# Two-layer network trunk mixing RWKV, LRU and HGRN branches between feed-forward blocks

A Trainium2 kernel in raw Bass, and a series of changes to it. Each change is traced through the code, then its result is given.

Each engine runs its own program with a loop over `L = 2` layers, on 320 token columns held in shared on-chip buffers. The Sync engine streams weight blocks into the two `raw` buffers, and the PE multiplies them into two pairs of `dps` banks, counted by `block_done`; the Scalar and Vector engines read each pair out and release it through `pair_free`. The mixers, among them four HGRN heads per layer, use the four `mx` banks and many views over a few scratch buffers such as `xs`, `dd` and `ho`. Order between engines comes only from semaphores, most of them with counts that grow by layer and head; on the Vector engine itself, `fence()` separates dependent instructions.

## The inputs

The reference program's inputs, by name, type and shape:

~~~text
x_prompt: float32 [1, 256, 1024]
x_sample: float32 [8, 8, 1024]
state_rwkv: float32 [2, 8, 8, 64, 64]
state_shift: float32 [2, 8, 1792]
state_lru: float32 [2, 8, 512]
state_conv: float32 [2, 8, 3, 512]
state_hgrn: float32 [2, 8, 4, 128, 128]
ffn1_pre_g: float32 [2, 1024]
ffn1_post_g: float32 [2, 1024]
ffn1_wg: float32 [2, 1024, 2816]
ffn1_wu: float32 [2, 1024, 2816]
ffn1_wd: float32 [2, 2816, 1024]
mix_pre_g: float32 [2, 1024]
mix_post_g: float32 [2, 1024]
w_in: float32 [2, 1024, 7936]
rwkv_mu: float32 [2, 1792]
rwkv_w0: float32 [2, 512]
rwkv_w2: float32 [2, 64, 512]
rwkv_a0: float32 [2, 512]
rwkv_a2: float32 [2, 64, 512]
rwkv_g2: float32 [2, 128, 512]
rwkv_k_k: float32 [2, 512]
rwkv_k_a: float32 [2, 512]
rwkv_r_k: float32 [2, 8, 64]
rwkv_ln_g: float32 [2, 512]
rwkv_ln_b: float32 [2, 512]
lru_conv_w: float32 [2, 4, 512]
lru_conv_b: float32 [2, 512]
lru_wa: float32 [2, 8, 64, 64]
lru_ba: float32 [2, 512]
lru_wx: float32 [2, 8, 64, 64]
lru_bx: float32 [2, 512]
lru_lam: float32 [2, 512]
hgrn_lb_logits: float32 [2, 512]
hgrn_norm_g: float32 [2, 512]
proj_a: float32 [2, 512, 1024]
proj_b: float32 [2, 512, 1024]
proj_c: float32 [2, 512, 1024]
w_out: float32 [2, 1024, 1024]
ffn2_pre_g: float32 [2, 1024]
ffn2_post_g: float32 [2, 1024]
ffn2_wg: float32 [2, 1024, 2816]
ffn2_wu: float32 [2, 1024, 2816]
ffn2_wd: float32 [2, 2816, 1024]
~~~

## The kernel

This version passes the check below. Parts that the changes do not touch are left out, as marked.

~~~python
from contextlib import ExitStack
import numpy as np
import concourse.bass as bass
from concourse import mybir
F32 = mybir.dt.float32
F32R = mybir.dt.float32r
U32 = mybir.dt.uint32
ALU = mybir.AluOpType
ACT = mybir.ActivationFunctionType
AX = mybir.AxisListType
P = 128
D = 1024
KD = D // P
L = 2
TP = 256
NB = 8
TS = 8
T = TP + NB * TS
DFF = 2816
KF = DFF // P
CH = 64
NCH = T // CH
HP = 4
BLK = 2048
EPS = 1e-6
GN_EPS = 64e-5
EM05 = float(np.exp(-0.5))
B_F1, B_A, B_B, B_C, B_G0, B_G1, B_PROJ, B_OUT, B_F2, NBLK = 0, 34, 42, 46, 54, 58, 66, 72, 76, 110
NFF = 2 * (B_A - B_F1)
Q_F1, Q_A, Q_B, Q_C, Q_G0, Q_G1, Q_PROJ, Q_OUT, Q_F2, NPAIR = 0, 26, 34, 38, 46, 50, 58, 70, 74, 100
PARAMS = [("ffn1_pre_g", 8), ("ffn1_post_g", 8), ("mix_pre_g", 8), ("mix_post_g", 8), ("ffn2_pre_g", 8),
# ... lines 32 to 34 left out
PCOL = {}
# ... lines 36 to 39 left out
NPARAM = _n
# ... lines 41 to 66 left out
CONST_AT = constants()[1]
NCONST = sum(w for _, w in CONST_AT.values())
def trunk(nc, xT, wstream, smallw, params, logits, consts, st_shift, st_rwkv, st_lru, st_conv, st_hgrn,
          yT, o_shift, o_rwkv, o_lru, o_conv, o_hgrn):
    ctx = ExitStack()
    with ctx:
        def sb(name, *shape):
            return ctx.enter_context(nc.sbuf_tensor(name, [P, *shape], F32))
        def shared(name, *shape, views=()):
            with ExitStack() as before:
                split = [before.enter_context(nc.sbuf_tensor(n, [P, *s], F32R)) for n, s in views]
            return sb(name, *shape), *split
        def sem(name):
            return ctx.enter_context(nc.semaphore(name))
        cst = sb("cst", NCONST)
        def const(name, *shape):
            a, w = CONST_AT[name]
            v = cst[:, a:a + w]
            return v.rearrange("p (a b) -> p a b", a=shape[0]) if shape else v
# ... lines 86 to 102 left out
        E = sb("E", 5, NCH, P)
        YE = sb("YE", NCH, P)
# ... lines 105 to 117 left out
        ssn = sb("ssn", NB, CH)
        hs = sb("hs", NB, P)
        hsn = sb("hsn", NB, P)
        shift_in = sb("shift_in", 14, NB)
# ... lines 122 to 128 left out
        gs, h32 = ov[:, 60:62, :], ov[:, 62:64, :]
        gate, pbc, oa, lo = ov[:, 0:24, :], ov[:, 24:48, :], ov[:, 48:52, :], ov[:, 52:64, :]
        ob, oc = pbc[:, 0:4, :], pbc[:, 8:12, :]
        pa = gate[:, 0:14, :]
        logd, cum, cumm, kk0, kp, bb, gam, igam, gamm = (gate[:, 14 + i, :] for i in range(9))
        xs, dd = pair[:, 0:3, :], pair[:, 3:6, :]
        kksq, rkr, nrm = (dd[:, i, :] for i in range(3))
        sqf = sq[:, :, :].rearrange("p a t -> p (a t)")
        hof = ho[:, :, :].rearrange("p a t -> p (a t)")
        def chunks(v):
            return v.rearrange("p (c s) -> p c s", c=NCH)
        abq = sqf.rearrange("p (c k s) -> p c k s", c=NCH, k=4)
        ao = [chunks(hof[:, 640 * i:640 * (i + 1)]) for i in range(2)]
        tinv, tinvt = chunks(hof[:, 1280:1920]), chunks(hof[:, 1920:2560])
        y_, ysq = (zs[:, :, :].rearrange("p c s -> p (c s)")[:, i * T:(i + 1) * T] for i in range(2))
        dev, sd = (ktok[:, :, :].rearrange("p c s -> p (c s)")[:, i * T:(i + 1) * T] for i in range(2))
        rsd = btok[:, :, :].rearrange("p c s -> p (c s)")[:, 0:T]
        def streams(v):
            return v.rearrange("p (b v) -> p b v", b=NB)
        ub = streams(zs[:, :, :].rearrange("p c s -> p (c s)")[:, 0:512])
        vb, tmpb = streams(hof[:, 0:512]), streams(hof[:, 640:1152])
        hq, hf, hk = xs[:, 0, :], xs[:, 1, :], xs[:, 2, :]
        pre, suf, gzs = dd[:, 0, :], dd[:, 1, :], dd[:, 2, :]
        qp, ks, att, sgq, sgf, sgz, osb, osq = (ho[:, i, :] for i in range(8))
        qps = qp, zs[:, :, :].rearrange("p c s -> p (c s)")[:, T:2 * T]
        kss = ks, ktok[:, :, :].rearrange("p c s -> p (c s)")[:, T:2 * T]
        vt3 = sqf[:, 0:384].rearrange("p (c v) -> p c v", c=3)
        kt3 = sqf[:, 384:768].rearrange("p (c v) -> p c v", c=3)
        hvb = streams(sqf[:, 768:1792])
        hst = sqf[:, 1792:2048].rearrange("p (b v) -> p b v", b=2)
        hv = ktok[:, :, :].rearrange("p c s -> p (c s)")[:, 0:T]
        hrt = zs[:, :, :].rearrange("p c s -> p (c s)")[:, 0:T]
        hrs = btok[:, :, :].rearrange("p c s -> p (c s)")[:, 0:T]
        XPW = 3 + TP + NB * (3 + TS)
        xp = pair[:, :, :].rearrange("p a t -> p (a t)")[:, 0:4 * XPW].rearrange("p (k n) -> p k n", k=4)
        xc, lr, li, la = sq[:, 0:4, :], sq[:, 4:8, :], ho[:, 0:4, :], ho[:, 4:8, :]
        lth, lb_, lge = lo[:, 0:4, :], lo[:, 4:8, :], lo[:, 8:12, :]
        merged = pbc[:, 12:20, :]
        dps = ctx.enter_context(nc.psum_tensor("dps", [P, 4, 512], F32))
        mx = ctx.enter_context(nc.psum_tensor("mx", [P, 4, 512], F32))
        mx01 = mx[:, 0:2, :].rearrange("p b n -> p (b n)")
        mx23 = mx[:, 2:4, :].rearrange("p b n -> p (b n)")
        names = """const_loaded lg_loaded x_loaded prm_loaded prm_ready sw_loaded shift_loaded lru_loaded ss_loaded hs_loaded
        block_done proj_half x_new sq_ready hi_ready lo_ready uf_ready uh_ready sum_done rt_ready u_ready silu_ready h_ready
        lgexp_in lgexp_out zero_ready eps_ready pa_ready pbc_ready lora_in_ready lora_act_ready lora_done lora_ready
        kk0_ready kksq_ready kn_done norm_ready rkr_ready rk_done cum_ready cumm_ready gam_ready ve_ready
        e_ready abq_done abq_ready tok_done tok_ready ao_ready z_done z_ready pt_done t_ready
# ... lines 176 to 179 left out
        lru_out_ready lru_stored
        hsig_ready hq_ready att_done qk_ready ht_done ht_ready hkt_ready hst1_done hst1_ready
        hb_ready hst_done o_done osq_ready om_done osd_ready oc_ready hs_stored hsn_ready
        merged_ready y_stored shift_free lru_free ss_free hs_free""".split()
        S = {n: sem(n) for n in names}
        w_loaded = [sem("w_loaded0"), sem("w_loaded1")]
        pair_free = [sem("pair_free0"), sem("pair_free1")]
        def pcol(name, i, n=1):
            a = PCOL[name]
            return prm[:, a + i:a + i + n] if isinstance(i, int) else prm[:, bass.ds(i + a, n)]
        def tiles_at(t, i, n):
            return t[:, i:i + n, :] if isinstance(i, int) else t[:, bass.ds(i, n), :]
        def tile_at(t, i):
            return t[:, i, :] if isinstance(i, int) else t[:, bass.ds(i, 1), :].rearrange("p a t -> p (a t)")
        def wait_block(eng, l, j):
            eng.wait_ge(S["block_done"], l * NBLK + (j + 3))
        def wait_apart(eng, name, value):
            value = eng.to_reg(value)
            eng.wait_ge(S["const_loaded"], 16)
            eng.wait_ge(S[name], value)
# ... lines 200 to 204 left out
            def load(l, i, b, s):
                sp.dma_start(raw[s][:, :], wstream[bass.ds(l * NBLK + i * 2 + (b + s), 1), :, :]
                             .rearrange("a p n -> (a p) n")).then_inc(w_loaded[s], 16)
# ... lines 208 to 229 left out
            def lay(t, l):
                return t[bass.ds(l, 1)]
# ... lines 232 to 282 left out
        def _(pe):
            pe.sem_inc(S["block_done"], 2)
            pe.wait_ge(S["const_loaded"], 16)
            def block_in(l, half, s):
                pe.wait_ge(w_loaded[s], (l * (NBLK // 2) + half) * 16 + 16)
            def pair_wait(l, qhalf, s):
                pe.wait_ge(pair_free[s], l * (NPAIR // 2) + qhalf + 1)
            def tiles(s, kt, width, src, half, cols=(0, 1), col0=0, fresh=None):
                w = raw[s][:, 0:kt * width].rearrange("p (k n) -> p k n", k=kt)
                for c in cols:
                    for k in range(kt):
                        if fresh and c == 0 and k % 2 == 0:
                            u_wait(*fresh, k)
                        m = pe.matmul(dps[:, 2 * half + c, 0:T], w[:, k, (col0 + c) * P:(col0 + c + 1) * P],
                                      src[:, k, :], start=k == 0, stop=k == kt - 1, skip_group_check=True)
                return m
            def norm_sum(l, idx, turns=range(4)):
                for j in turns:
                    pe.wait_ge(S["sq_ready"], l * 24 + (4 * idx + j + 1))
                    for k in (2 * j, 2 * j + 1):
                        m = pe.matmul(mx[:, 3, 0:T], ones, sq[:, k, :], start=k == 0, stop=k == KD - 1,
                                      skip_group_check=True)
                    if j == 3:
                        m.then_inc(S["sum_done"], 1)
            def u_wait(l, n, k):
                pe.wait_ge(S["u_ready"], l * 12 + (4 * n + k // 2 + 1))
            def dense(l, b, q, turns, n_in=None):
                with pe.Fori(0, turns) as i:
                    for s in range(2):
                        block_in(l, i + b // 2, s)
                        pair_wait(l, i + q // 2, s)
                        tiles(s, KD, 256, u, s, fresh=None if n_in is None or s else (l, n_in))\
                            .then_inc(S["block_done"], 1)
# ... lines 316 to 326 left out
            def ffn(l, b, q, f):
                def split_in(i, j):
                    pe.wait_ge(S["lo_ready"], l * NFF + i * 2 + (B_A * f + j + 3))
# ... lines 330 to 336 left out
                for j in range(12):
                    half, part = j // 3, j % 3
                    pe.wait_ge(S["lo_ready"], l * NFF + (B_A * f + KF + j + 3))
                    if part == 0:
                        pair_wait(l, (q + KF + half) // 2, half % 2)
                    pe.wait_ge(S["h_ready"], l * 22 + (11 * f + 1 + (4, 8, 11)[part]))
                    split_tiles(j % 2, 8 if part < 2 else 6, hfh, hfl, half % 2, first=part == 0, last=part == 2,
                                k0=8 * part).then_inc(S["block_done"], 1)
                    if j in (4, 7, 10):
                        norm_sum(l, 4 * f + 1, (j // 3 - 1,))
                norm_sum(l, 4 * f + 1, (3,))
            def key_sums(l, p):
                n = l * HP + p
                pe.wait_ge(S["kksq_ready"], n + 1)
                pe.matmul(mx[:, 3, 0:T], blk, kksq, start=True, stop=True).then_inc(S["kn_done"], 1)
                pe.wait_ge(S["rkr_ready"], n + 1)
                pe.matmul(mx[:, 1, 0:T], blk, rkr, start=True, stop=True).then_inc(S["rk_done"], 1)
            def attention(l, p, chunks_):
                n = l * HP + p
                for c in chunks_:
                    if c >= 2:
                        pe.wait_ge(S["abq_ready"], n * 5 + (c - 1))
                    pe.matmul(mx[:, c % 2, 0:256], E[:, 2, c, :], E[:, 0:2, c, :], start=True, stop=True,
                              skip_group_check=True)
                    pe.matmul(mx[:, c % 2, 256:512], E[:, 3, c, :], E[:, 0:2, c, :], start=False, stop=True,
                              skip_group_check=True).then_inc(S["abq_done"], 1)
            def rwkv_pair(l, p, more):
                n = l * HP + p
                def filler(f):
                    s, c = f // 2, f % 2
                    if c == 0:
                        block_in(l, p + B_C // 2, s)
                        pair_wait(l, p + Q_C // 2, s)
                    m = tiles(s, KD, 256, u, s, cols=(c,))
                    if c == 1:
                        m.then_inc(S["block_done"], 1)
# ... lines 373 to 413 left out
                for c in range(NCH - 1):
                    pe.matmul(mx[:, 0, 0:CH], abq[:, c, 2, :], vtok[:, c, :], start=True, stop=c == 0)\
                        .then_inc(S["p_done"], 1) if c == 0 else \
                        pe.matmul(mx[:, 0, 0:CH], abq[:, c, 2, :], vtok[:, c, :], start=True, stop=False)
                    if c > 0:
# ... lines 419 to 468 left out
            def hgrn_head(l, p):
                n = l * 4 + p
                SPAN = [(0, P), (P, 2 * P), (2 * P, T)]
                def filler(f):
                    s, c = f // 2, f % 2
                    if c == 0:
                        block_in(l, p + B_G1 // 2, s)
                        pair_wait(l, p + Q_G1 // 2, s)
                    m = tiles(s, KD, 256, u, s, cols=(c,))
                    if c == 1:
                        m.then_inc(S["block_done"], 1)
                pe.wait_ge(S["oc_ready"], n + 1)
                pe.wait_ge(S["hsig_ready"], n + 1)
                for c, (a, b) in enumerate(SPAN):
                    m = pe.transpose(mx[0:b - a, 2, c * P:(c + 1) * P], hv[:, a:b], ident)
                m.then_inc(S["ht_done"], 1)
                filler(0)
                pe.wait_ge(S["hq_ready"], n + 1)
                for a, b in SPAN:
                    m = pe.matmul(mx[0:b - a, 0, a:b], hk[:, a:b], hq[:, a:b], start=True, stop=True)
                m.then_inc(S["att_done"], 1)
                for li in range(7):
                    pe.wait_ge(S["qk_ready"], n * 7 + (li + 1))
                    for a, b in SPAN if li < 3 else SPAN[:2]:
                        m = pe.matmul(mx[0:b - a, (li + 1) % 2, a:b], kss[li % 2][:, a:b], qps[li % 2][:, a:b], start=True, stop=True)
                    m.then_inc(S["att_done"], 1)
                pe.wait_ge(S["hkt_ready"], n + 1)
                for c, (a, b) in enumerate(SPAN):
                    m = pe.transpose(mx[0:b - a, 3, c * P:(c + 1) * P], kss[1][:, a:b], ident)
                m.then_inc(S["ht_done"], 1)
                filler(1)
                pe.wait_ge(S["ht_ready"], n * 2 + 2)
                pe.matmul(mx[:, 2, 0:P], kt3[:, 0, :], vt3[:, 0, :], start=True, stop=True)
                pe.matmul(mx[:, 2, P:2 * P], kt3[:, 1, :], vt3[:, 1, :], start=True, stop=True)\
                    .then_inc(S["hst1_done"], 1)
                pe.wait_ge(S["hb_ready"], n + 1)
                for j in range(2):
                    m = pe.matmul(mx[:, j, :], kt3[0:CH, 2, :], hvb[0:CH, 4 * j:4 * j + 4, :], start=True, stop=True)
                m.then_inc(S["hst_done"], 1)
                pe.wait_ge(S["hst1_ready"], n + 1)
                pe.wait_ge(S["hs_loaded"], n * 16 + 16)
                pe.matmul(mx[:, 3, 0:P], vt3[:, 0, :], att[:, 0:P], start=True, stop=True)
                pe.matmul(mx[:, 3, P:2 * P], vt3[:, 1, :], att[:, P:2 * P], start=True, stop=False)
                pe.matmul(mx[:, 3, P:2 * P], hst[:, 0, :], qps[1][:, P:2 * P], start=False, stop=True)
                pe.matmul(mx[:, 3, 2 * P:T], vt3[0:CH, 2, :], att[0:CH, 2 * P:T], start=True, stop=False)
                for b in range(NB):
                    t0 = TP + b * TS
                    m = pe.matmul(mx[:, 3, t0:t0 + TS], hs[:, b, :], qps[1][:, t0:t0 + TS], start=False, stop=b == NB - 1)
                m.then_inc(S["o_done"], 1)
                pe.wait_ge(S["osq_ready"], n + 1)
                pe.matmul(mx[:, 2, 0:T], ones, osq, start=True, stop=True).then_inc(S["om_done"], 1)
                filler(2)
                filler(3)
            with pe.Fori(0, L) as l:
                ffn(l, B_F1, Q_F1, 0)
                norm_sum(l, 2)
                dense(l, B_A, Q_A, 3, n_in=1)
                for s in range(2):
                    block_in(l, B_A // 2 + 3, s)
                    pair_wait(l, Q_A // 2 + 3, s)
                    tiles(s, KD, P, u, s, cols=(0,)).then_inc(S["block_done"], 1)
                dense(l, B_B, Q_B, 1)
                pe.wait_ge(S["sw_loaded"], l * 16 + 16)
                pe.wait_ge(S["lora_act_ready"], l + 1)
                for kind in range(3):
                    if kind:
                        pe.wait_ge(S["lora_ready"], l * 3 + kind)
                    a, b, which = ((0, CH, 0), (CH, P, 0), (0, P, 1))[kind]
                    src = kp if kind == 2 else bb
                    for j in range(4):
                        m = pe.matmul(mx[:, j, 0:T], sw[a:b, which, j * P:(j + 1) * P], src[a:b, :], start=True, stop=True)
# ... lines 540 to 544 left out
                with pe.Fori(0, HP - 1) as p:
                    rwkv_pair(l, p, True)
                rwkv_pair(l, HP - 1, False)
                dense(l, B_G0, Q_G0, 1)
                pe.wait_ge(S["xc_ready"], l + 1)
                for kind in range(2):
# ... lines 551 to 554 left out
                    m.then_inc(S["lg_done"], 1)
                dense(l, B_G0 + 2, Q_G0 + 2, 1)
                with pe.Fori(0, 4) as p:
                    hgrn_head(l, p)
                pe.wait_ge(S["ob_ready"], l + 1)
                pe.wait_ge(S["oc_ready"], l * 4 + 5)
                for br, src in enumerate((oa, ob, oc)):
                    for s in range(2):
                        block_in(l, B_PROJ // 2 + br, s)
                        for half in range(2):
                            pair_wait(l, (Q_PROJ + 4 * br + 2 * s) // 2, half)
                            m = tiles(s, 4, 512, src, half, col0=2 * half)
                            m.then_inc(S["block_done"] if half else S["proj_half"], 1)
                wait_apart(pe, "merged_ready", l + 1)
                for j in range(4):
# ... lines 570 to 577 left out
        def _(act):
            def fn(out, in_, f, **kw):
                return nc.scalar.activation(out, in_, f, **kw)
# ... lines 581 to 586 left out
            def root(l, idx):
                act.wait_ge(S["sum_done"], l * 6 + (idx + 1))
                fn(rt[:, :], mx[:, 3, 0:T], ACT.Sqrt, scale=1.0 / D, bias=epst[:, 0:1]).then_inc(S["rt_ready"], 1)
            def norm(l, idx):
                for j in range(4):
                    act.wait_ge(S["x_new"], l * 12 + (4 * (idx // 2) + j + 1))
                    fn(sq[:, 2 * j:2 * j + 2, :], x[:, 2 * j:2 * j + 2, :], ACT.Square).then_inc(S["sq_ready"], 1)
                root(l, idx)
            def read_squared(l, j, s, k):
                wait_block(act, l, j)
                src = dps[:, 2 * s:2 * s + 2, 0:T]
                fn(sq[:, k:k + 2, :], src, ACT.Square).then_inc(S["sq_ready"], 1)
                fn(ho[:, k:k + 2, :], src, ACT.Copy).then_inc(pair_free[s], 1)
            def split_hi(l, i, j, s, f):
                act.wait_ge(w_loaded[s], (l * (NBLK // 2) + i + ((0, B_F2)[f] + j) // 2) * 16 + 16)
                wait_block(act, l, i * 2 + ((0, B_F2)[f] + j - 2))
                fn(whi[s][:, :], raw[s][:, :], ACT.Copy).then_inc(S["hi_ready"], 1)
            def read_pair(l, j, s, dst, f, n=2):
                wait_block(act, l, j)
                return fn(dst, dps[:, 2 * s:2 * s + n, 0:T], f)
            def ffn(l, b, f):
# ... lines 608 to 614 left out
                with act.Fori(0, KF // 2) as i:
                    act.wait_ge(S["h_ready"], l * 22 + i + (11 * f + 1))
                    read_pair(l, i * 2 + b, 0, gs[:, :, :], ACT.Silu).then_inc(pair_free[0], 1)
                    for s in range(2):
                        split_hi(l, i, 2 + s, s, f)
# ... lines 620 to 625 left out
            def key_square(n):
                act.wait_ge(S["kk0_ready"], n + 1)
                fn(kksq, kk0, ACT.Square).then_inc(S["kksq_ready"], 1)
            def key_norm(n):
                act.wait_ge(S["kn_done"], n + 1)
                fn(nrm, mx[:, 3, 0:T], ACT.Sqrt).then_inc(S["norm_ready"], 1)
            def decays(n):
                act.wait_ge(S["cumm_ready"], n + 1)
                fn(gam, cum, ACT.Exp)
                fn(igam, cum, ACT.Exp, scale=-1.0)
                fn(gamm, cumm, ACT.Exp).then_inc(S["gam_ready"], 1)
                for h in range(2):
                    r = slice(CH * h, CH * h + CH)
                    m = fn(E[r, 4, :, r], chunks(xs[r, 2, :]), ACT.Copy)
                m.then_inc(S["ve_ready"], 1)
            def rwkv_pair(l, p, more):
# ... lines 642 to 644 left out
                act.wait_ge(S["tok_done"], n * 3 + 2)
                fn(ktok[:, :, :], chunks(mx01[:, 0:640]), ACT.Copy).then_inc(S["tok_ready"], 1)
                act.wait_ge(S["tok_done"], n * 3 + 3)
                fn(vtok[:, :, :], chunks(mx[:, 2, 0:T]), ACT.Copy).then_inc(S["tok_ready"], 1)
                for li in range(1, 6):
# ... lines 650 to 653 left out
                    if li == 2:
                        read_pair(l, p * 2 + B_C, 0, tiles_at(pbc, p * 4 + 8, 2), ACT.Copy).then_inc(pair_free[0], 1)
                    if li == 3 and more:
                        key_square(n + 1)
# ... lines 658 to 666 left out
                fn(sd, mx[:, 3, 0:T], ACT.Sqrt, scale=1.0 / CH, bias=epst[:, 1:2]).then_inc(S["sd_ready"], 1)
                read_pair(l, p * 2 + (B_C + 1), 1, tiles_at(pbc, p * 4 + 10, 2), ACT.Copy).then_inc(pair_free[1], 1)
            def head_functions(l, p):
                for dst, t in ((sgq, 8), (sgf, 12), (sgz, 20)):
                    fn(dst, tile_at(pbc, p + t), ACT.Sigmoid)
                fn(hv, tile_at(pbc, p + 16), ACT.Copy).then_inc(S["hsig_ready"], 1)
            def hgrn_head(l, p, more):
# ... lines 674 to 688 left out
                for s in range(2):
                    read_pair(l, p * 2 + (B_G1 + s), s, tiles_at(gate, p * 4 + 8 + 2 * s, 2), ACT.Sigmoid)\
                        .then_inc(pair_free[s], 1)
            with act.Fori(0, L) as l:
                ffn(l, B_F1, 0)
# ... lines 694 to 700 left out
                with act.Fori(0, 3) as i:
                    for s in range(2):
                        read_pair(l, i * 2 + (B_A + s), s, tiles_at(pa, i * 4 + 2 * s, 2), ACT.Copy)\
                            .then_inc(pair_free[s], 1)
                for s in range(2):
                    read_pair(l, B_A + 6 + s, s, pa[:, 12 + s:13 + s, :], ACT.Copy, n=1).then_inc(pair_free[s], 1)
                act.drain().then_inc(S["pa_ready"], 1)
                act.wait_ge(S["lora_in_ready"], l + 1)
                fn(bb[0:CH, :], xs[0:CH, 0, :], ACT.Tanh)
                fn(bb[CH:P, :], xs[CH:P, 0, :], ACT.Copy)
                fn(kp, xs[:, 1, :], ACT.Sigmoid).then_inc(S["lora_act_ready"], 1)
                for s in range(2):
                    read_pair(l, B_B + s, s, pbc[:, 2 * s:2 * s + 2, :], ACT.Copy).then_inc(pair_free[s], 1)
                for kind in range(3):
                    act.wait_ge(S["lora_done"], l * 3 + (kind + 1))
                    for j in range(4):
                        dst, src = lo[:, 4 * kind + j, :], mx[:, j, 0:T]
                        if kind < 2:
                            m = fn(dst, src, ACT.Sigmoid, bias=pcol(("rwkv_w0", "rwkv_a0")[kind], j))
                        else:
                            m = fn(dst, src, ACT.Copy)
                    m.then_inc(S["lora_ready"], 1)
                for s in range(2):
                    read_pair(l, B_B + 2 + s, s, pbc[:, 4 + 2 * s:6 + 2 * s, :], ACT.Copy).then_inc(pair_free[s], 1)
                key_square(l * HP)
                decays(l * HP)
                key_norm(l * HP)
                with act.Fori(0, HP - 1) as p:
                    rwkv_pair(l, p, True)
                rwkv_pair(l, HP - 1, False)
                act.drain().then_inc(S["pbc_ready"], 1)
                act.wait_ge(S["oa_ready"], l * 4 + 5)
                fn(lge, pbc[:, 4:8, :], ACT.Gelu_apprx_tanh)
                for s in range(2):
                    read_pair(l, B_G0 + s, s, gate[:, 2 * s:2 * s + 2, :], ACT.Sigmoid).then_inc(pair_free[s], 1)
                for kind in range(2):
                    act.wait_ge(S["lg_done"], l * 2 + (kind + 1))
                    for j in range(4):
                        m = fn((lr, li)[kind][:, j, :], mx[:, j, 0:T], ACT.Sigmoid,
                               bias=pcol(("lru_ba", "lru_bx")[kind], j))
                    m.then_inc(S["lgate_ready"], 1)
                act.wait_ge(S["lam_ready"], l + 1)
                for j in range(4):
                    fn(la[:, j, :], lr[:, j, :], ACT.Exp, scale=spc[:, 4, j:j + 1])
                for j in range(4):
                    m = fn(lth[:, j, :], lr[:, j, :], ACT.Tanh, scale=spc[:, 5, j:j + 1])
                m.then_inc(S["a_ready"], 1)
                act.wait_ge(S["b2_ready"], l + 1)
                fn(lth, lb_, ACT.Sqrt).then_inc(S["bs_ready"], 1)
                for s in range(2):
                    read_pair(l, B_G0 + 2 + s, s, gate[:, 4 + 2 * s:6 + 2 * s, :], ACT.Sigmoid)\
                        .then_inc(pair_free[s], 1)
                act.wait_ge(S["ob_ready"], l + 1)
                head_functions(l, 0)
                with act.Fori(0, 3) as p:
                    hgrn_head(l, p, True)
                hgrn_head(l, 3, False)
                for j in range(4):
                    read_squared(l, B_OUT + j, j % 2, 2 * j)
                root(l, 3)
                ffn(l, B_F2, 1)
        @block.vector
        def _(dve):
            def tt(out, a, b, op):
                return nc.vector.tensor_tensor(out, a, b, op)
            def mul(out, a, b):
                return nc.vector.tensor_tensor(out, a, b, ALU.mult)
            def stt(out, in0, scalar, in1, op0, op1):
                return nc.vector.scalar_tensor_tensor(out=out, in0=in0, scalar=scalar, in1=in1, op0=op0, op1=op1)
            def ts(out, in0, s1, op0, s2=None, op1=None):
                if op1 is None:
                    return nc.vector.tensor_scalar(out, in0, s1, None, op0)
                return nc.vector.tensor_scalar(out, in0, s1, s2, op0, op1)
# ... lines 774 to 778 left out
            dve.sem_inc(S["oc_ready"], 1)
            dve.sem_inc(pair_free[0], 1)
            dve.sem_inc(pair_free[1], 1)
            nc.vector.memset(epst[:, 0:1], EPS).then_inc(S["eps_ready"], 1)
            nc.vector.memset(epst[:, 1:2], GN_EPS).then_inc(S["eps_ready"], 1)
# ... lines 784 to 801 left out
            fence()
            def norm_in(l, idx, gname, split=False):
                dve.wait_ge(S["rt_ready"], l * 6 + (idx + 1))
                nc.vector.reciprocal(rs[:, :], rt[:, :])
                fence()
                def low(j):
                    k = slice(2 * j, 2 * j + 2)
                    dve.wait_ge(S["uh_ready"], l * 8 + (idx + j + 1))
                    tt(ul[:, k, :], u[:, k, :], uh[:, k, :].bitcast(F32), ALU.subtract).then_inc(S["u_ready"], 1)
                for j in range(4):
                    for k in (2 * j, 2 * j + 1):
                        m = stt(u[:, k, :], x[:, k, :], pcol(gname, k), rs[:, :], ALU.mult, ALU.mult)
                    m.then_inc(S["uf_ready" if split else "u_ready"], 1)
                    if split and j:
                        low(j - 1)
                if split:
                    low(3)
            def norm_out(l, idx, gname, step):
                dve.wait_ge(S["rt_ready"], l * 6 + (idx + 1))
                nc.vector.reciprocal(rs[:, :], rt[:, :])
                fence()
                for j in range(4):
# ... lines 824 to 826 left out
                    k = slice(2 * j, 2 * j + 2)
                    stt(x[:, k, :], ho[:, k, :], step, x[:, k, :], ALU.mult, ALU.add).then_inc(S["x_new"], 1)
            def ffn(l, b, f):
                names = (("ffn1_pre_g", "ffn1_post_g"), ("ffn2_pre_g", "ffn2_post_g"))[f]
                q = (Q_F1, Q_F2)[f]
                def split_lo(i, j, s):
                    dve.wait_ge(S["hi_ready"], l * NFF + i * 2 + (B_A * f + j + 1))
                    tt(wlo[s][:, :], raw[s][:, :], whi[s][:, :].bitcast(F32), ALU.subtract).then_inc(S["lo_ready"], 1)
# ... lines 835 to 837 left out
                with dve.Fori(0, KF // 2) as i:
                    split_lo(i, 2, 0)
                    dve.wait_ge(pair_free[0], l * (NPAIR // 2) + i + (q // 2 + 2))
                    wait_block(dve, l, i * 2 + (b + 1))
                    mul(h32, dps[:, 2:4, 0:T], gs[:, :, :]).then_inc(pair_free[1], 1)
                    fence()
                    nc.vector.tensor_copy(tiles_at(hfh, i * 2, 2), h32)
# ... lines 845 to 876 left out
            def half(kind, h, a, b):
                r = slice(CH * h, CH * h + CH)
                return mul(E[r, kind, :, r], chunks(a[r, :]), chunks(b[r, :]))
            r_, k_, v_ = (xs[:, i, :] for i in range(3))
            def prepare(l, p, step):
                n = l * HP + p
                a_ = tile_at(lo, p + 4)
                if step == 0:
                    token_shift(l, pa, 0, 3, p, parts=(0,))
                elif step == 1:
                    token_shift(l, pa, 0, 3, p, parts=(1,))
                    fence()
                    mul(kk0, k_, pcol("rwkv_k_k", p).to_broadcast([P, T])).then_inc(S["kk0_ready"], 1)
                elif step == 2:
                    ts(logd, tile_at(lo, p), -EM05, ALU.mult)
                    ts(bb, a_, 1.0, ALU.subtract, pcol("rwkv_k_a", p), ALU.mult)
                    fence()
                    nc.vector.tensor_tensor_scan(cum, seg_a, logd, 0.0, ALU.mult, ALU.add)
                    stt(kp, bb, 1.0, k_, ALU.add, ALU.mult)
                    fence()
                elif step == 3:
                    tt(cumm, cum, logd, ALU.subtract).then_inc(S["cumm_ready"], 1)
                    stt(rkr, r_, pcol("rwkv_r_k", p), kp, ALU.mult, ALU.mult).then_inc(S["rkr_ready"], 1)
                elif step == 4:
                    dve.wait_ge(S["rk_done"], n + 1)
                    mul(tile_at(oa, p), mx[:, 1, 0:T], v_)
                else:
                    dve.wait_ge(S["norm_ready"], n + 1)
                    ts(nrm, nrm, 1e-12, ALU.max)
                    fence()
                    nc.vector.reciprocal(nrm, nrm)
                    fence()
                    mul(kksq, kk0, nrm)
                    fence()
                    mul(bb, kksq, a_)
                    fence()
            def masks(l, p, chunks_):
                n = l * HP + p
                for c in chunks_:
                    dve.wait_ge(S["abq_done"], n * 5 + (c + 1))
                    mask = mask_p if c < NCH - 1 else mask_s
                    mul(abq[:, c, :, :].rearrange("p (a k) s -> p a (k s)", a=2),
                        mx[:, c % 2, :].rearrange("p (a m) -> p a m", a=2),
                        mask.unsqueeze(1).to_broadcast([P, 2, 2 * P])).then_inc(S["abq_ready"], 1)
# ... lines 921 to 925 left out
                def level_part(li):
                    nch = NCH if li <= 2 else NCH - 1
                    return mul(ao[li % 2][:, 0:nch, :], abq[:, 0:nch, 0, :],
                               level[:, li, :].unsqueeze(1).to_broadcast([P, nch, P]))
# ... lines 930 to 982 left out
                def own_stream(src):
                    mul(tmpb, streams(src), maskb)
                    fence()
                    nc.vector.tensor_reduce(ps1[:, :], tmpb.rearrange("p b v -> p v b"), AX.X, ALU.add)
                    fence()
# ... lines 988 to 1033 left out
            def rglru(l):
# ... lines 1035 to 1080 left out
                nc.vector.tensor_copy(lru_out[:, :, 1:NB + 1],
                                      lr[:, :, TP:T].rearrange("p k (b n) -> p k b n", b=NB)[:, :, :, TS - 1])\
                    .then_inc(S["lru_out_ready"], 1)
                mul(ob, lr, lge).then_inc(S["ob_ready"], 1)
# ... lines 1085 to 1088 left out
            def hgrn_head(l, p):
                n = l * 4 + p
                dve.wait_ge(S["hsig_ready"], n + 1)
                mul(hq, sgq, tile_at(pbc, p + 8))
                ts(hf, sgf, lbc[:, 0, :][:, bass.ds(p, 1)], ALU.mult, lbc[:, 1, :][:, bass.ds(p, 1)], ALU.add)
                mul(gzs, sgz, tile_at(pbc, p + 20))
                nc.vector.memset(suf, 1.0)
                nc.vector.memset(att, 0.0)
                fence()
                nc.vector.tensor_copy(pre, hf)
                ts(hk, hf, -1.0, ALU.mult, 1.0, ALU.add).then_inc(S["hq_ready"], 1)
                def keep(mask, bank, small=True):
                    mask = mask.bitcast(U32)
                    nc.vector.copy_predicated(att[:, 0:TP].rearrange("p (c t) -> p c t", c=2),
                                              mask.unsqueeze(1).to_broadcast([P, 2, P]),
                                              mx[:, bank, 0:TP].rearrange("p (c t) -> p c t", c=2))
                    if small:
                        nc.vector.copy_predicated(att[0:CH, TP:T], mask[0:CH, 0:CH], mx[0:CH, bank, TP:T])
                def factors(li):
                    h = 1 << li
                    e = T if li < 3 else TP
                    def part(v, which):
                        return v[:, 0:e].rearrange("p (n w) -> p n w", w=2 * h)[:, :, which * h:which * h + h]
                    def edge(v, which):
                        last = v[:, 0:e].rearrange("p (n w) -> p n w", w=2 * h)[:, :, which * h + h - 1:which * h + h]
                        return last.to_broadcast([P, e // (2 * h), h])
                    fence()
                    mul(part(qps[li % 2], 1), part(hq, 1), part(pre, 1))
                    mul(part(kss[li % 2], 0), part(hk, 0), part(suf, 0)).then_inc(S["qk_ready"], 1)
                    mul(part(suf, 0), part(suf, 0), edge(pre, 1))
                    fence()
                    mul(part(pre, 1), part(pre, 1), edge(pre, 0))
                factors(0)
                wait_apart(dve, "att_done", n * 8 + 1)
                keep(ident, 0)
                for li in range(7):
                    if li < 6:
                        factors(li + 1)
                    else:
                        fence()
                        mul(kss[1], hk, suf).then_inc(S["hkt_ready"], 1)
                        mul(qps[1], hq, pre)
                    wait_apart(dve, "att_done", n * 8 + (li + 2))
                    keep(level[:, li, :], (li + 1) % 2, li < 3)
                fence()
                dve.wait_ge(S["hs_free"], n + 1)
                dve.wait_ge(S["ht_ready"], n * 2 + 1)
                mul(hvb[0:CH, :, :], vt3[0:CH, 2, :].unsqueeze(1).to_broadcast([CH, NB, P]),
                    mask_b[0:CH, :].unsqueeze(2).to_broadcast([CH, NB, P])).then_inc(S["hb_ready"], 1)
                glast = pre[:, TP:T].rearrange("p (b t) -> p b t", b=NB)[:, :, TS - 1:TS]
                dve.wait_ge(S["hs_loaded"], n * 16 + 16)
                mul(hsn[:, :, :], hs[:, :, :], glast.to_broadcast([P, NB, P]))
                dve.wait_ge(S["hst1_done"], n + 1)
                nc.vector.tensor_copy(hst[:, 0, :], mx[:, 2, 0:P])
                fence()
                stt(hst[:, 1, :], hst[:, 0, :], pre[:, TP - 1:TP], mx[:, 2, P:2 * P], ALU.mult, ALU.add)\
                    .then_inc(S["hst1_ready"], 1)
                dve.wait_ge(S["hst_done"], n + 1)
                tt(hsn[:, :, :], hsn[:, :, :], streams(mx01), ALU.add).then_inc(S["hsn_ready"], 1)
                dve.wait_ge(S["osd_ready"], n + 1)
                nc.vector.reciprocal(hrs, hrt)
                fence()
                mul(osb, osb, hrs)
                fence()
                stt(tile_at(oc, p), osb, pcol("hgrn_norm_g", p), gzs, ALU.mult, ALU.mult).then_inc(S["oc_ready"], 1)
                fence()
            with dve.Fori(0, L) as l:
                nc.vector.tensor_copy(prm[:, :], tile_at(prm_all, l)).then_inc(S["prm_ready"], 1)
                ffn(l, B_F1, 0)
                norm_in(l, 2, "mix_pre_g")
                ts(spc[:, 3, :], pcol("lru_lam", 0, 4), -1.0, ALU.mult, 0.0, ALU.max)
                fence()
                dve.wait_ge(S["spln_ready"], l + 1)
                tt(spc[:, 3, :], spc[:, 3, :], spc[:, 2, :], ALU.add)
                fence()
                ts(spc[:, 4, :], spc[:, 3, :], -8.0, ALU.mult)
                ts(spc[:, 5, :], spc[:, 3, :], 8.0, ALU.mult).then_inc(S["lam_ready"], 1)
                dve.wait_ge(S["pa_ready"], l + 1)
                dve.wait_ge(S["shift_loaded"], l * 16 + 16)
                token_shift(l, pa, 12, 2, None).then_inc(S["lora_in_ready"], 1)
                dve.wait_ge(S["shift_free"], l + 1)
                nc.vector.tensor_copy(shift_out[:, :, 0:1], pa[:, :, TP - 1:TP])
                nc.vector.tensor_copy(shift_out[:, :, 1:NB + 1],
                                      pa[:, :, TP:T].rearrange("p k (b n) -> p k b n", b=NB)[:, :, :, TS - 1])\
                    .then_inc(S["shift_out_ready"], 1)
                fence()
                prepare(l, 0, 0)
                dve.wait_ge(S["lora_act_ready"], l + 1)
                prepare(l, 0, 1)
                dve.wait_ge(S["lora_ready"], l * 3 + 3)
                for step in range(2, 6):
                    prepare(l, 0, step)
                dve.wait_ge(S["gam_ready"], l * HP + 1)
                for kind, a, b in ((0, kksq, gamm), (1, r_, gam), (2, bb, igam), (3, kp, igam)):
                    for h in range(2):
                        m = half(kind, h, a, b)
                m.then_inc(S["e_ready"], 1)
                masks(l, 0, range(NCH))
                with dve.Fori(0, HP - 1) as p:
                    rwkv_pair(l, p, True)
                rwkv_pair(l, HP - 1, False)
                rglru(l)
                with dve.Fori(0, 4) as p:
                    hgrn_head(l, p)
                dve.wait_ge(S["hs_free"], l * 4 + 5)
                for br in range(3):
                    for s in range(2):
                        for half in range(2):
                            if half:
                                wait_block(dve, l, B_PROJ + 2 * br + s)
                            else:
                                dve.wait_ge(S["proj_half"], l * 6 + (2 * br + s + 1))
                            k = 4 * s + 2 * half
                            dst = merged[:, k:k + 2, :] if br == 0 else xs[:, 0:2, :]
                            mul(dst, dps[:, 2 * half:2 * half + 2, 0:T], gate[:, 8 * br + k:8 * br + k + 2, :])\
                                .then_inc(pair_free[half], 1)
                            if br:
                                fence()
# ... lines 1207 to 1211 left out
def tiles_first(a, n):
    a = a.reshape(a.shape[0], n, P, *a.shape[2:])
    return np.moveaxis(a, 2, 1)
def weight_blocks(w, k_parts, width, l):
    w = w[l].reshape(w.shape[1] // P, P, w.shape[2])
    out = []
    for c in range(0, w.shape[2], width):
        k = 0
        for kt in k_parts:
            part = np.moveaxis(w[k:k + kt, :, c:c + width], 0, 1).reshape(P, -1)
            blk = np.zeros((P, BLK), np.float32)
            blk[:, :part.shape[1]] = part
            out.append(blk)
            k += kt
    return out
def kernel(**inputs):
    import concourse.bacc as _bacc
    from concourse.bass_utils import run_bass_kernel_spmd as _run
    I = {k: np.asarray(v) for k, v in inputs.items()}
# ... lines 1231 to 1270 left out
    args = {k: nc.dram_tensor(f"in_{k}", v.shape, F32, kind="ExternalInput").ap() for k, v in arrays.items()}
    args.update({k: nc.dram_tensor(f"out_{k}", s, F32, kind="ExternalOutput").ap() for k, s in outs.items()})
# ... lines 1273 to 1287 left out
~~~

## The check

Each version is built for the chip and then run in the instruction-level simulator with its race detector on. The run must end, and the outputs must be finite and agree with the reference within bounds. A version can fail by a data race (a PSUM bank conflict among them), a semaphore race, a deadlock, NaN or inf, wrong values, a read of memory that it has not written, or a refusal by the build. The simulator fills memory that was never written with NaN and refuses most reads of bytes that still belong to an earlier tile.

## Change 1, to the kernel above

~~~diff
--- before.py
+++ after.py
@@ -739,6 +739,9 @@
                         m = fn((lr, li)[kind][:, j, :], mx[:, j, 0:T], ACT.Sigmoid,
                                bias=pcol(("lru_ba", "lru_bx")[kind], j))
                     m.then_inc(S["lgate_ready"], 1)
+                for s in range(2):
+                    read_pair(l, B_G0 + 2 + s, s, gate[:, 4 + 2 * s:6 + 2 * s, :], ACT.Sigmoid)\
+                        .then_inc(pair_free[s], 1)
                 act.wait_ge(S["lam_ready"], l + 1)
                 for j in range(4):
                     fn(la[:, j, :], lr[:, j, :], ACT.Exp, scale=spc[:, 4, j:j + 1])
@@ -747,9 +750,6 @@
                 m.then_inc(S["a_ready"], 1)
                 act.wait_ge(S["b2_ready"], l + 1)
                 fn(lth, lb_, ACT.Sqrt).then_inc(S["bs_ready"], 1)
-                for s in range(2):
-                    read_pair(l, B_G0 + 2 + s, s, gate[:, 4 + 2 * s:6 + 2 * s, :], ACT.Sigmoid)\
-                        .then_inc(pair_free[s], 1)
                 act.wait_ge(S["ob_ready"], l + 1)
                 head_functions(l, 0)
                 with act.Fori(0, 3) as p:
@@ -1171,12 +1171,8 @@
                 nc.vector.tensor_copy(shift_out[:, :, 1:NB + 1],
                                       pa[:, :, TP:T].rearrange("p k (b n) -> p k b n", b=NB)[:, :, :, TS - 1])\
                     .then_inc(S["shift_out_ready"], 1)
-                fence()
-                prepare(l, 0, 0)
-                dve.wait_ge(S["lora_act_ready"], l + 1)
-                prepare(l, 0, 1)
-                dve.wait_ge(S["lora_ready"], l * 3 + 3)
-                for step in range(2, 6):
+                wait_apart(dve, "lora_ready", l * 3 + 3)
+                for step in range(6):
                     prepare(l, 0, step)
                 dve.wait_ge(S["gam_ready"], l * HP + 1)
                 for kind, a, b in ((0, kksq, gamm), (1, r_, gam), (2, bb, igam), (3, kp, igam)):
~~~

The Scalar engine's second pair of gate-block reads moves ahead of the `lam_ready` wait, and the Vector engine's first `prepare` steps move, without their `fence()`, behind one `wait_apart` on `lora_ready`. Two things are to be checked: whether the `lora_ready` wait orders the earlier `token_shift` before `prepare` rewrites its buffers, and whether `dense(l, B_G0 + 2, ...)` can signal `block_done` without a later Scalar step.

`token_shift(l, pa, 12, 2, None).then_inc(S["lora_in_ready"], 1)` signals when its last Vector instruction completes. Scalar holds at `act.wait_ge(S["lora_in_ready"], l + 1)`, reads `xs` into `bb` and `kp`, and afterwards raises `lora_ready` once per `kind`, three times a layer. The Trainium skill's PSUM page calls Scalar's queue a strict FIFO, so `l * 3 + 3` follows this layer's `token_shift`, Scalar's reads of `xs` and the `lora_act_ready` increment. The `shift_out` copies only read `pa`, which `prepare` also takes as a source. The first place holds.

`dense(l, B_G0 + 2, Q_G0 + 2, 1)` waits in `block_in` on the weight load and in `pair_wait` for `pair_free[s]` at `l * 50 + 25`. In layer 0 that is the one initial increment plus 24 releases. The 24th belongs to `read_pair(l, B_G0 + s, s, ...)`, which stands earlier on Scalar's queue. The PE issues this `dense` straight after the `lg_done` increments and waits on neither `a_ready` nor `bs_ready`. `block_done` therefore reaches `l * 110 + 59` and `+ 60`, the values that the moved reads ask for. Their writes to `gate[:, 4:8, :]` stay behind the `oa_ready` wait that also stands ahead of the first pair's writes to `gate`.

Verdict: it passes the check.

Result: the version passed the check.

## Change 2, on top of change 1

~~~diff
--- before.py
+++ after.py
@@ -1131,6 +1131,8 @@
                     wait_apart(dve, "att_done", n * 8 + (li + 2))
                     keep(level[:, li, :], (li + 1) % 2, li < 3)
                 fence()
+                mul(ks, hk, suf).then_inc(S["hkt_ready"], 1)
+                mul(qp, hq, pre)
                 dve.wait_ge(S["hs_free"], n + 1)
                 dve.wait_ge(S["ht_ready"], n * 2 + 1)
                 mul(hvb[0:CH, :, :], vt3[0:CH, 2, :].unsqueeze(1).to_broadcast([CH, NB, P]),
~~~

In the Vector engine's `hgrn_head`, two multiplies are added after the level loop, writing `ks` with an increment of `hkt_ready`, and `qp`. Two things are to be checked: whether the last-level matmuls have finished reading `ks` before it is rewritten, and whether the `hkt_ready` value `n + 1` is reached in every head only after `kss[1]` is written.

The level-6 matmuls read `kss[0]` and `qps[0]`, which are `ks` and `qp`. They raise `att_done` to `n * 8 + 8`, and the Vector engine waits for that value in its iteration `li = 6`, ahead of the last `keep`. The added multiplies come after it, and the PE's later steps read `kss[1]` and `qps[1]`. The first place holds.

`hkt_ready` now rises twice per head: at `mul(kss[1], hk, suf).then_inc(S["hkt_ready"], 1)` and at the added line. The PE waits for `n + 1`. After head 0 the count is 2, and head 1 begins only on `oc_ready`, raised after both increments. In head 1 `pe.wait_ge(S["hkt_ready"], n + 1)` asks for 2 and passes at once.

The PE needs `qk_ready` 14 for its level-6 matmuls, raised by `factors(6)`, and then goes straight to the transposes of `kss[1]`. The Vector engine, whose last wait on the PE was for `att_done` 15, the level-5 matmuls, may then still be writing `kss[1]`. Nothing orders that write against the transposes' read, so the two race.

Verdict: it fails with a data race.

Result: the version failed with a data race.

~~~text
RaceCondition: Single-core race (core 0)
WRITE(tmp) without proper synchronization with prior op READ(tmp) which is PE instruction #2655, but this WRITE is only synchronized with PE instructions through #2652.
Prior Instruction I-2161 :  PE Matmult wait:S[hkt_ready]>=R[PE_tmp_2085] out=[dt.float32@mx_set+1536:[[2048, 128], [1, 128]]] in=[dt.float32@cst_set:[[2504, 128], [1, 128]], dt.float32@tmp_set+3520:[[4160, 128], [1, 128]]] start_tensor_calc=True stop_tensor_calc=True is_transpose=True tile_size=(128, 128) tile_position=(0, 0) 
Current Instruction I-5164 : DVE TensorTensor out=[dt.float32@tmp_set+3520:[[4160, 128], [1, 320]]] in=[dt.float32@tmp_set+640:[[4160, 128], [1, 320]], dt.float32@tmp_set+1280:[[4160, 128], [1, 320]]] op=AluOpType.mult  update:S[hkt_ready]++1
~~~

## Change 3, on top of change 1

~~~diff
--- before.py
+++ after.py
@@ -490,11 +490,11 @@
                 for li in range(7):
                     pe.wait_ge(S["qk_ready"], n * 7 + (li + 1))
                     for a, b in SPAN if li < 3 else SPAN[:2]:
-                        m = pe.matmul(mx[0:b - a, (li + 1) % 2, a:b], kss[li % 2][:, a:b], qps[li % 2][:, a:b], start=True, stop=True)
+                        m = pe.matmul(mx[0:b - a, (li + 1) % 2, a:b], ks[:, a:b], qp[:, a:b], start=True, stop=True)
                     m.then_inc(S["att_done"], 1)
                 pe.wait_ge(S["hkt_ready"], n + 1)
                 for c, (a, b) in enumerate(SPAN):
-                    m = pe.transpose(mx[0:b - a, 3, c * P:(c + 1) * P], kss[1][:, a:b], ident)
+                    m = pe.transpose(mx[0:b - a, 3, c * P:(c + 1) * P], ks[:, a:b], ident)
                 m.then_inc(S["ht_done"], 1)
                 filler(1)
                 pe.wait_ge(S["ht_ready"], n * 2 + 2)
@@ -509,11 +509,11 @@
                 pe.wait_ge(S["hs_loaded"], n * 16 + 16)
                 pe.matmul(mx[:, 3, 0:P], vt3[:, 0, :], att[:, 0:P], start=True, stop=True)
                 pe.matmul(mx[:, 3, P:2 * P], vt3[:, 1, :], att[:, P:2 * P], start=True, stop=False)
-                pe.matmul(mx[:, 3, P:2 * P], hst[:, 0, :], qps[1][:, P:2 * P], start=False, stop=True)
+                pe.matmul(mx[:, 3, P:2 * P], hst[:, 0, :], qp[:, P:2 * P], start=False, stop=True)
                 pe.matmul(mx[:, 3, 2 * P:T], vt3[0:CH, 2, :], att[0:CH, 2 * P:T], start=True, stop=False)
                 for b in range(NB):
                     t0 = TP + b * TS
-                    m = pe.matmul(mx[:, 3, t0:t0 + TS], hs[:, b, :], qps[1][:, t0:t0 + TS], start=False, stop=b == NB - 1)
+                    m = pe.matmul(mx[:, 3, t0:t0 + TS], hs[:, b, :], qp[:, t0:t0 + TS], start=False, stop=b == NB - 1)
                 m.then_inc(S["o_done"], 1)
                 pe.wait_ge(S["osq_ready"], n + 1)
                 pe.matmul(mx[:, 2, 0:T], ones, osq, start=True, stop=True).then_inc(S["om_done"], 1)
@@ -1104,7 +1104,7 @@
                                               mx[:, bank, 0:TP].rearrange("p (c t) -> p c t", c=2))
                     if small:
                         nc.vector.copy_predicated(att[0:CH, TP:T], mask[0:CH, 0:CH], mx[0:CH, bank, TP:T])
-                def factors(li):
+                for li in range(7):
                     h = 1 << li
                     e = T if li < 3 else TP
                     def part(v, which):
@@ -1113,24 +1113,20 @@
                         last = v[:, 0:e].rearrange("p (n w) -> p n w", w=2 * h)[:, :, which * h + h - 1:which * h + h]
                         return last.to_broadcast([P, e // (2 * h), h])
                     fence()
-                    mul(part(qps[li % 2], 1), part(hq, 1), part(pre, 1))
-                    mul(part(kss[li % 2], 0), part(hk, 0), part(suf, 0)).then_inc(S["qk_ready"], 1)
+                    mul(part(qp, 1), part(hq, 1), part(pre, 1))
+                    mul(part(ks, 0), part(hk, 0), part(suf, 0)).then_inc(S["qk_ready"], 1)
                     mul(part(suf, 0), part(suf, 0), edge(pre, 1))
                     fence()
                     mul(part(pre, 1), part(pre, 1), edge(pre, 0))
-                factors(0)
-                wait_apart(dve, "att_done", n * 8 + 1)
-                keep(ident, 0)
-                for li in range(7):
-                    if li < 6:
-                        factors(li + 1)
-                    else:
+                    if li == 0:
+                        wait_apart(dve, "att_done", n * 8 + 1)
+                        keep(ident, 0)
                         fence()
-                        mul(kss[1], hk, suf).then_inc(S["hkt_ready"], 1)
-                        mul(qps[1], hq, pre)
                     wait_apart(dve, "att_done", n * 8 + (li + 2))
                     keep(level[:, li, :], (li + 1) % 2, li < 3)
                 fence()
+                mul(ks, hk, suf).then_inc(S["hkt_ready"], 1)
+                mul(qp, hq, pre)
                 dve.wait_ge(S["hs_free"], n + 1)
                 dve.wait_ge(S["ht_ready"], n * 2 + 1)
                 mul(hvb[0:CH, :, :], vt3[0:CH, 2, :].unsqueeze(1).to_broadcast([CH, NB, P]),
~~~

`hgrn_head` now uses the single buffers `qp` and `ks` in place of the alternating `qps` and `kss`, and each level's factors are computed after the previous level's `keep`. Two things are to be checked: whether `att_done` shows level `li`'s matmuls complete before `qp` and `ks` are rewritten, and whether the final `qp` is complete before the output matmuls that follow `hst1_ready` read it.

The PE raises `att_done` eight times per head: once after the `hk`/`hq` matmuls and once per level, on the last matmul of its `SPAN`. The Trainium skill's TensorE page says matmuls complete in program order, so that increment covers the two or three of a level. Level `li` brings the count to `n * 8 + (li + 2)`. The Vector loop waits for exactly that in iteration `li`, before iteration `li + 1` writes `qp` and `ks`; after `li = 6` the wait for `n * 8 + 8` precedes `mul(ks, hk, suf)`. Iteration `li` raises `qk_ready` before it waits, so neither engine waits in a circle. The first place holds.

`mul(qp, hq, pre)` carries no increment. Behind it in the same strict FIFO stand a `fence()` and the `stt(hst[:, 1, :], ...)` that raises `hst1_ready` to `n + 1`. The PE's reads of `qp[:, P:2 * P]` and `qp[:, t0:t0 + TS]` follow `pe.wait_ge(S["hst1_ready"], n + 1)`. The transposes read `ks` behind `hkt_ready`, which rises once per head. Both reads find finished factors.

Verdict: it passes the check.

Result: the version passed the check.
